# A change to a kernel

A Trainium2 kernel in raw Bass. Each change is traced through the code before it is run; then its result is given, and at the end why.

## The inputs

From the reference program:

~~~python
D_MODEL = 1024
BATCH = 1
SEQ = 256
DEPTH = 2
DEC_BATCH = 1
DEC_SEQ = 64
PAST_LEN = 512
CHUNK = 64
EPS = 1e-6
NEG_INF = -1e30
POOL_WINDOWS = (2, 4, 8, 16)
POOL_GROUPS = 4
POOL_GROUP_DIM = D_MODEL // 8
POOL_WIDTH = POOL_GROUPS * POOL_GROUP_DIM
POOL_HIST = 16 - 1
SWA_HEADS = 8
SWA_KV_HEADS = 2
SWA_HEAD_DIM = 64
SWA_GROUP = SWA_HEADS // SWA_KV_HEADS
SWA_WIDTH = SWA_HEADS * SWA_HEAD_DIM
SWA_KV_WIDTH = SWA_KV_HEADS * SWA_HEAD_DIM
WINDOW = 128
WINDOW_CHUNKS = WINDOW // CHUNK
BAND = WINDOW + CHUNK
NUM_BUCKETS = 32
MAX_DISTANCE = 128
MLA_HEADS = 8
MLA_NOPE_DIM = 64
MLA_ROPE_DIM = 32
MLA_QK_DIM = MLA_NOPE_DIM + MLA_ROPE_DIM
MLA_V_DIM = 64
MLA_Q_LORA = 384
MLA_KV_LORA = 256
MLA_WIDTH = MLA_HEADS * MLA_V_DIM
ROPE_THETA = 10000.0
Q_BLOCK = 128
N_BRANCH = 3
D_FF = -(-8 * D_MODEL // (3 * 256)) * 256
OFF_SWA_Q = POOL_WIDTH
OFF_SWA_K = OFF_SWA_Q + SWA_WIDTH
OFF_SWA_V = OFF_SWA_K + SWA_KV_WIDTH
OFF_MLA_Q = OFF_SWA_V + SWA_KV_WIDTH
~~~

The reference program's inputs, by name, type and shape:

~~~text
x_prompt: float32 [1, 256, 1024]
x_sample: float32 [1, 64, 1024]
cache_mla_latent: float32 [2, 1, 512, 256]
cache_mla_krope: float32 [2, 1, 512, 32]
cache_swa_k: float32 [2, 1, 128, 2, 64]
cache_swa_v: float32 [2, 1, 128, 2, 64]
state_pool: float32 [2, 1, 15, 512]
rel_bias: float32 [32, 8]
norm_mix: float32 [2, 1024]
w_in: float32 [2, 1024, 5024]
pool_w: float32 [2, 4, 128, 128]
pool_scale: float32 [2, 512]
swa_q_norm: float32 [2, 64]
swa_k_norm: float32 [2, 64]
swa_sink: float32 [2, 8]
mla_q_norm: float32 [2, 384]
mla_w_qup: float32 [2, 384, 768]
mla_kv_norm: float32 [2, 256]
mla_w_kvup: float32 [2, 256, 1024]
mla_qk_q_norm: float32 [2, 96]
mla_qk_k_norm: float32 [2, 96]
w_branch_pool: float32 [2, 512, 1024]
w_branch_swa: float32 [2, 512, 1024]
w_branch_mla: float32 [2, 512, 1024]
w_out: float32 [2, 1024, 1024]
norm_ffn: float32 [2, 1024]
w_gate_up: float32 [2, 1024, 5632]
w_down: float32 [2, 2816, 1024]
~~~

## The kernel

This version passes the check below. Parts that the changes do not touch are left out, as marked.

~~~python
import math
from contextlib import ExitStack
import concourse.bass as bass
import numpy as np
from concourse import mybir
F32 = mybir.dt.float32
F32R = mybir.dt.float32r
ALU = mybir.AluOpType
ACT = mybir.ActivationFunctionType
AX = mybir.AxisListType
ds = bass.ds
DEPTH, D, SEQ, DEC, PAST = 2, 1024, 256, 64, 512
T = SEQ + DEC
KC = D // 128
DFF = 2816
FC = DFF // 128
EPS = 1e-6
CHUNK, WINDOW, BAND = 64, 128, 192
MH, QK, NOPE, ROPE = 8, 96, 64, 32
ROWS = NOPE + 2 * ROPE
NKEY = SEQ + DEC + PAST
KP = NKEY // 2
SK = (DEC + PAST) // 2
KB = -(-NKEY // 128)
# ... lines 25 to 28 left out
U_KVK, U_KVV, U_KV, U_KR, U_QL, U_POOL, U_SK, U_SV, U_SQ, U_PW, U_QUP, U_GATE, U_MERGE, U_OUT, U_FFN, U_DOWN = (
    0, 1, 2, 4, 5, 8, 12, 13, 14, 18, 19, 22, 46, 58, 66, 110)
NU = 132
# ... lines 32 to 38 stand in the diff
QT = 6
ITEMS, SW_ITEMS = 9, 5
BR_GATES = 12
# ... lines 42 to 58 left out
TABLE = ((0, 0, 64, 32), (0, 32, 64, 32), (0, 96, 64, 32), (1, 32, 96, 32),
# ... lines 60 to 62 left out
VSLOT = (3, 4, 5, 6, 0, 1, 2)
HALF = 64
LATENTS = (((0, 128), (128, 256), (256, PAST)), ((0, 128), (128, PAST)))
CKV0 = (0, 4)
def fresh(kb):
    return slice(0 if kb < KB - 1 else HALF, 128)
# ... lines 69 to 75 left out
class Signals:
    def __init__(self, sem):
        self.x_in = [sem(f"x_in{i}") for i in range(3)]
        self.warm_zero = sem("warm_zero")
        self.par_in = sem("par_in")
# ... lines 81 to 89 left out
        self.mix_split = sem("mix_split")
        self.sum_high = sem("sum_high")
        self.swk_low = sem("swk_low")
        self.rstd_ready = sem("rstd_ready")
        self.cache_lat = [sem(f"cache_lat{i}") for i in range(3)]
        self.first_high = sem("first_high")
        self.first_low = sem("first_low")
        self.cache_kr = sem("cache_kr")
        self.cache_k = sem("cache_k")
        self.cache_v = sem("cache_v")
        self.cache_hist = sem("cache_hist")
        self.brel_mm = sem("brel_mm")
# ... lines 102 to 118 left out
        self.kn_full = sem("kn_full")
        self.v_full = sem("v_full")
        self.k_square = sem("k_square")
        self.k_ssq = sem("k_ssq")
        self.k_std = sem("k_std")
        self.k_recip = sem("k_recip")
        self.kn_ready = sem("kn_ready")
        self.kn_rope = sem("kn_rope")
        self.v_ready = sem("v_ready")
        self.kt_full = sem("kt_full")
# ... lines 129 to 143 left out
        self.ckv_cache_high = sem("ckv_cache_high")
# ... lines 145 to 159 left out
        self.q_plain = sem("q_plain")
        self.q_sine = sem("q_sine")
        self.q_pair = sem("q_pair")
# ... lines 163 to 168 stand in the diff
        self.s_sub = sem("s_sub")
        self.p_ready = sem("p_ready")
        self.p_norm = sem("p_norm")
# ... lines 172 to 195 left out
def trunk(nc, w_all, x_in, par_in, cst_in, rb_in, oh_in, lat_in, kr_in, swk_in, swv_in, hist_in,
          y_out, lat_out, kr_out, k_out, v_out, pool_out, scratch):
    base = [(nc.sbuf_base + 63) // 64 * 64]
    def at(name, shape, dt, offset):
        return nc.alloc_sbuf_tensor_at(name, shape, dt, offset=offset)
# ... lines 201 to 238 left out
    Kt = sb("Kt", [ROWS, MH, NKEY])
    V = sb("V", [128, 7, 512])
    rQ = base[0]
    Q = sb("Q", [ROWS, MH, T])
# ... lines 243 to 246 left out
    base[0] = rz + 10240
    Kn = at("Kn", [128, 2, MH, ROWS], F32, rz)
    sqn = at("sqn", [128, 2, 512], F32, rz + 2 * MH * ROWS * 4)
# ... lines 250 to 255 stand in the diff
    PTm = at("PTm", [128, 1280], F32, rz + 1408 * 4)
    Vz = at("Vz", [128, 512], F32, rz + (1408 + 1280) * 4)
    BH = at("BH", [128, KC, T], F32R, r1)
# ... lines 259 to 271 left out
    ckvH = at("ckvH", [128, 2, NKEY], F32R, o)
# ... lines 273 to 277 left out
    ckv = at("ckv", [128, 2, NKEY], F32, o)
# ... lines 279 to 282 left out
    WKH = at("WKH", [128, 2, 1024], F32R, o)
    WKL = at("WKL", [128, 2, 1024], F32R, o + 8192)
# ... lines 285 to 298 left out
    rk = at("rk", [128, KB, MH], F32, o + 2 * KB * ROPE * 4 + KB * MH * 4)
# ... lines 300 to 309 left out
    psum = nc.alloc_psum_tensor("psum", [128, 8, 512], F32)
# ... lines 311 to 315 left out
    def kbank(kb):
        return 4 + 2 * (kb % 2)
# ... lines 318 to 322 left out
    def col(c, l, rows=slice(0, 128), n=1):
# ... lines 324 to 331 left out
    def used(l, u):
        if u >= U_DOWN:
            half, i = divmod(u - U_DOWN, FC // 2)
# ... lines 335 to 394 left out
    def _(sp):
        lat = lat_in[0:1].rearrange("a p c n -> (a p) c n")
        sp.dma_start(raw[:, U_KVV, :], w_all[stored(U_KVV)]).then_inc(raw_ready[U_KVV], 16)
        sp.dma_start(raw[:, U_KVK, :], w_all[stored(U_KVK)]).then_inc(raw_ready[U_KVK], 16)
# ... lines 399 to 408 stand in the diff
        sp.dma_start(X[:, 4:8, :], x_in[:, 4:8, :]).then_inc(s.x_in[2], 16)
        sp.dma_start(raw[:, 3, :], w_all[stored(3)]).then_inc(raw_ready[3], 16)
        sp.dma_start(rb[:], rb_in).then_inc(s.rb_in, 16)
        sp.dma_start(onehot[:], oh_in).then_inc(s.rb_in, 16)
        sp.dma_start(cst[:, S_COR:S_OWN], cst_in[:, K_COR:K_COR + 66]).then_inc(s.cst_in, 16)
        sp.dma_start(cos[64:96, :], cst_in[64:96, K_TAB:K_TAB + T]).then_inc(s.cst_in, 16)
        sp.dma_start(sin[96:128, :], cst_in[96:128, K_TAB:K_TAB + T]).then_inc(s.cst_in, 16)
        for i in range(1, EARLY):
            for q in range(RING):
                sp.wait_ge(s.split_ready, i * RING + (q - RING + 1) + (i * RING + q in (U_QUP + 4, U_QUP + 5)))
                sp.dma_start(raw[:, q, :], w_all[stored(i * RING + q)]).then_inc(raw_ready[q], 16)
# ... lines 420 to 422 left out
                if 4 <= n < 12:
                    table, row, at_row, rows = TABLE[n - 4]
                    sp.dma_start((cos, sin)[table][row:row + rows, :],
                                 cst_in[at_row:at_row + rows, K_TAB:K_TAB + T]).then_inc(s.tab_in, 16)
                if n < 8:
                    if n == 0:
                        sp.wait_ge(s.brel_copied, 1)
                    sp.dma_start(scratch.rearrange("h (q r) -> h q r", r=257)[n:n + 1, :, 0:255],
                                 brel[n:n + 1, None, 0:255].to_broadcast([1, 64, 255])).then_inc(s.brel_out, 16)
                    continue
                n -= 8
                if n == 0:
                    sp.wait_ge(s.brel_out, 128)
                kv, t = divmod(n, 4)
                src = scratch[n, 63:63 + 64 * 256].rearrange("(q r) -> q r", q=64)[:, 0:BAND]
                sp.dma_start(bias[t % 2 * 64:t % 2 * 64 + 64, 2 * kv + t // 2, :], src).then_inc(s.bias_in, 16)
        for l in range(DEPTH):
            if l > 0:
                for u in range(l * NU, l * NU + EARLY * RING):
                    sp.wait_ge(s.split_ready, u - RING + 1 + (u % NU in (U_QUP + 4, U_QUP + 5)))
                    sp.dma_start(raw[:, u % RING, :], w_all[stored(u)]).then_inc(raw_ready[u % RING], 16)
            with sp.Fori(l * NU // RING + EARLY, (l + 1) * NU // RING) as i:
                for q in range(RING):
                    sp.wait_ge(s.split_ready, i * RING + (q - RING + 1))
                    sp.dma_start(raw[:, q, :], w_all[ds(i * RING + q, 1)].rearrange("a p n -> (a p) n")) \
                        .then_inc(raw_ready[q], 16)
        for k in range(KC):
            sp.wait_ge(s.x_ready, 16 * DEPTH + k + 1)
            sp.dma_start(y_out[:, k:k + 1, :], X[:, k:k + 1, :]).then_inc(s.y_done, 16)
        sp.wait_ge(s.y_done, 16 * KC)
        sp.wait_ge(s.out_lat, 16 * DEPTH)
# ... lines 454 to 456 left out
    def _(pe):
        mm = nc.tensor.matmul
# ... lines 459 to 512 left out
        def stat_mix(l, which):
# ... lines 514 to 521 left out
            for n in range(direct):
                pe.wait_ge(s.sq_ready, KC - direct + n + 1)
                mm(psum[:, b, 0:T], ones, SQ[:, (KC - direct + n) % 4, :], start=n == 0, stop=False).then_inc(s.sq_used, 1)
            mm(psum[:, b, 0:T], ones, ssum[:], start=False, stop=True).then_inc(s.stat_full, 1)
# ... lines 526 to 536 left out
        def rope_columns(l):
            open_tile(l, T_KR)
            pe.wait_ge(s.split_ready, l * NU + U_KR + 1)
            for k in range(KC):
                half = slice(k % 2 * 64, k % 2 * 64 + 64)
                last = mm(psum[half, tbank(T_KR), 0:T], WF[:, k, :], X[:, k, :], start=k < 2, stop=k >= KC - 2)
            last.then_inc(s.tile_full, 1)
        def key_rows(l, kb):
# ... lines 545 to 549 left out
            elif kb == 1:
                pe.wait_ge(s.x_ready, 16 * l + 7)
                pe.wait_ge(s.ckv_ready, CKV0[l] + 2)
            elif kb == CACHED:
                pe.wait_ge(s.tile_free, l * NT + T_QL + 2)
                pe.wait_ge(s.ckv_ready, CKV0[l] + len(LATENTS[l]) + 1)
            elif kb != CACHED + 1:
                pe.wait_ge(s.kn_ready, l * KB + kb - 1)
            if kb == 2:
                pe.wait_ge(s.ckv_ready, CKV0[l] + len(LATENTS[l]))
# ... lines 560 to 565 stand in the diff
                mm(out, ckvH[:, c, keys], wh[:, c], start=c == 0, stop=False)
                mm(out, ckvL[:, c, keys], wh[:, c], start=False, stop=False)
            if kb == 0 and l > 0:
                pe.wait_ge(s.split_ready, l * NU + U_KVK + 1)
            for c in range(2):
                if l == kb == 0:
                    pe.wait_ge(s.split_ready if c else s.first_low, 2 if c else 3)
                last = mm(out, ckvH[:, c, keys], wl[:, c], start=False, stop=c == 1)
            last.then_inc(s.kn_full, 1)
        def value_rows(l, kb):
# ... lines 576 to 578 left out
            elif kb == 0:
                pe.wait_ge(s.high_ready, l * NU + U_KVV + 1)
                pe.wait_ge(s.x_ready, 16 * l + 6)
            elif kb == 1:
                pe.wait_ge(s.x_ready, 16 * l + 8)
            elif kb == CACHED:
                pe.wait_ge(s.tile_free, l * NT + T_QL + 3)
            elif kb != CACHED + 1:
# ... lines 587 to 592 stand in the diff
                mm(out, ckvH[:, c, keys], WKH[:, U_KVV, c * 512:c * 512 + 512], start=c == 0, stop=False)
                mm(out, ckvL[:, c, keys], WKH[:, U_KVV, c * 512:c * 512 + 512], start=False, stop=False)
            if kb == 0 and l > 0:
                pe.wait_ge(s.split_ready, l * NU + U_KVV + 1)
            for c in range(2):
                if l == kb == 0:
                    pe.wait_ge(s.first_low, 1 + c)
                last = mm(out, ckvH[:, c, keys], WKL[:, U_KVV, c * 512:c * 512 + 512], start=False, stop=c == 1)
            last.then_inc(s.v_full, 1)
        def turn_keys(l, kb):
            pe.wait_ge(s.kn_rope, l * KB + kb + 1)
            pe.wait_ge(s.kn_ready, l * KB + kb + 1)
            for h in range(MH):
                if kb > 0 and h % 4 == 0:
                    if h == 0:
                        pe.wait_ge(s.kt_act, l * KB + kb)
                    else:
                        pe.wait_ge(s.kt_dve, l * KB + kb)
                last = nc.tensor.transpose(psum[:, h // 4, (h % 4) * 128:(h % 4) * 128 + 128], Kn[:, kb % 2, h, :], ident)
                if h % 4 == 3:
                    last.then_inc(s.kt_full, 1)
        def scores(l, i, part=0):
            if i == 0:
                pe.wait_ge(s.kt_act, l * KB + KB)
                pe.wait_ge(s.kt_dve, l * KB + KB)
# ... lines 618 to 620 left out
            if i == SW_ITEMS and part == 0:
                pe.wait_ge(s.tile_free, l * NT + T_Q + MH)
                pe.wait_ge(s.q_pair, 4 * l + 4)
            if i < 5:
                k0, nk, _, _, _ = SWA[i]
                for tp in range(2):
                    for h in range(2):
                        for kv in range(2):
                            rows, half = slice(kv * 64, kv * 64 + 64), slice(h * 64, h * 64 + 64)
# ... lines 630 to 679 left out
        def values(l, i):
# ... lines 681 to 687 left out
            if i < 5:
# ... lines 689 to 696 left out
                else:
                    pe.wait_ge(s.pt_copied_act, l * ITEMS + i + 1)
                    for tp in range(2):
                        rows = slice(tp * 64, tp * 64 + 64)
# ... lines 701 to 709 left out
            else:
# ... lines 711 to 715 left out
                rows = [slice(0, 64), slice(64, 128)]
# ... lines 717 to 756 left out
        for l in range(DEPTH):
# ... lines 758 to 768 left out
            if l == 0:
                pe.wait_ge(s.rb_in, 32)
                pe.wait_ge(s.kr_square, 1)
                mm(psum[0:8, 3, 256:512], rb[:], onehot[:], start=True, stop=True).then_inc(s.brel_mm, 1)
# ... lines 773 to 785 left out
            for kb in range(CACHED, KB):
                key_rows(l, kb)
                value_rows(l, kb)
                if kb > CACHED:
                    turn_keys(l, kb - 1)
            for q in range(10):
                dense(l, U_POOL + q, T_POOL + q)
                if q == 7:
# ... lines 794 to 801 stand in the diff
            for half in range(2):
                t = T_TV + half
                open_tile(l, t)
                for e, c0 in enumerate((VBLK[0:3], VBLK[3:5])[half]):
# ... lines 806 to 808 left out
            for tp in range(2):
                pe.wait_ge(s.sq_swq, 4 * l + 2 * tp + 2)
                for i in range(SW_ITEMS):
                    c = 32 + 4 * i + tp
                    for h in range(2):
                        half = slice(h * 64, h * 64 + 64)
# ... lines 815 to 826 left out
            for q in range(QT):
# ... lines 828 to 834 left out
                last.then_inc(s.tile_full, 1 if q < QT - 1 else MH - QT + 1)
# ... lines 836 to 904 left out
    def _(act):
        A = nc.scalar.activation
        def high(l, u):
# ... lines 908 to 917 left out
            nc.scalar.copy(home(u)[0], raw[:, u % RING, :]).then_inc(s.high_ready, 2 if u == U_QL else 1)
        def rope_half(l):
            act.wait_ge(s.tile_full, l * NT + T_KR + 1)
            nc.scalar.copy(krt[64:128, 1, :], psum[0:64, tbank(T_KR), 0:T]).then_inc(s.kr_half, 1)
        def cached_first(l):
            lat = lat_in[ds(l, 1)].rearrange("a p c n -> (a p) c n")
            act.dma_start(ckv[:, :, T:T + 128], lat[:, :, 0:128]).then_inc(s.cache_lat[0], 16)
            act.dma_start(krT[64:96, T:NKEY], kr_in[ds(l, 1)].rearrange("a p n -> (a p) n")).then_inc(s.cache_kr, 16)
        def cached_rest(l):
            lat = lat_in[ds(l, 1)].rearrange("a p c n -> (a p) c n")
            act.dma_start(ckv[:, :, T + 128:NKEY], lat[:, :, 128:PAST]).then_inc(s.cache_lat[1], 16)
        def cached_high(l, part):
            keys = slice(*(T + c for c in LATENTS[l][part]))
            act.wait_ge(s.cache_lat[part], 16 * l + 16)
            nc.scalar.copy(ckvH[:, :, keys], ckv[:, :, keys]).then_inc(s.ckv_cache_high, 1)
        def norm_chunk(l, which, k, high=True, square=True):
            if high:
                act.wait_ge(s.x_ready, 16 * l + 8 * which + k + 1)
                A(AH[:, k, :], X[:, k, :], ACT.Copy, scale=col((C_MIX, C_FFN)[which] + k, l)).then_inc(s.h_high, 1)
            if square:
                if k >= 4:
                    act.wait_ge(s.sq_used, 16 * l + 8 * which + k - 3)
                A(SQ[:, k % 4, :], X[:, k, :], ACT.Square).then_inc(s.sq_ready, 1)
# ... lines 941 to 946 left out
        def root(l, n, rows, width, count, e=eps):
# ... lines 948 to 953 left out
            A(stdk[0:rows, n % 2, 0:width], psum[0:rows, sbank(idx), 0:width], ACT.Sqrt, scale=1.0 / count,
              bias=e[0:rows]).then_inc(s.std_ready, 1)
        def rope_rows(l, part):
            b0, b1 = ((0, CACHED), (CACHED, KB))[part]
            act.wait_ge(s.kr_turned, 2 * l + part + 1)
            src = psum[:, 3, :].rearrange("p (b d) -> p b d", d=128)[:, 0:b1 - b0, 64:96]
            nc.scalar.copy(krn[:, b0:b1, :], src).then_inc(s.kr_rows, 1)
# ... lines 961 to 972 stand in the diff
                act.wait_ge(s.kr_mean, 2 * l + (1 if kb == 0 else 2))
            act.wait_ge(s.k_ssq, l * KB + kb + 1)
            A(rk[:, kb, :], ssq[:, kb, :], ACT.Sqrt, scale=1.0 / QK, bias=krm[:, 1, kb:kb + 1]).then_inc(s.k_std, 1)
        def key_columns(l, kb):
            r0 = fresh(kb).start
            if kb == 0:
                act.wait_ge(s.gains, l + 1)
            act.wait_ge(s.kt_full, 2 * (l * KB + kb) + 1)
            A(Kt[:, 0:4, KEY0[kb] + r0:KEY0[kb] + 128],
              psum[:, 0, :].rearrange("p (h n) -> p h n", h=4)[:, :, r0:128], ACT.Copy,
              scale=kgain[:]).then_inc(s.kt_act, 1)
        def query_pair(l, n):
# ... lines 985 to 988 left out
            nc.scalar.copy(Q[NOPE:ROWS, 2 * n + 1, :], Q[NOPE:ROWS, 2 * n, :]).then_inc(s.q_pair, 1)
        def root_stream(l, which):
            idx = 0 if which == 0 else NSTAT - 1
            act.wait_ge(s.stat_full, l * NSTAT + idx + 1)
            A(stdk[:, 0, 0:T], psum[:, sbank(idx), 0:T], ACT.Sqrt, scale=1.0 / D, bias=eps).then_inc(s.std_ready, 1)
        def gate_tanh(l, g):
            act.wait_ge(s.tile_free, l * NT + gate_tile(g) + 1)
            A(G[:, g, :], G[:, g, :], ACT.Tanh, scale=0.5).then_inc(s.gate_ready, 1)
# ... lines 997 to 1013 left out
        def turned(l, i):
            act.wait_ge(s.pt_full, l * ITEMS + i + 1)
            if i < 2:
                nc.scalar.copy(PTs[:, 256:512], psum[:, 3, 0:256]).then_inc(s.pt_copied_act, 1)
                return
            if i < SW_ITEMS:
                nc.scalar.copy(P2[:], psum[:, 3, 0:256]).then_inc(s.pt_copied_act, 1)
                return
            nc.scalar.copy(PTm[:, 768:1280], psum[:, 2, :]).then_inc(s.pt_copied_act, 1)
        def branch_high(l, i):
# ... lines 1024 to 1029 left out
            nc.scalar.copy(yAH[:, i - 1, :], psum[:, tbank(item_tile(i)), 0:T]).then_inc(s.ya_high, 1)
# ... lines 1031 to 1034 left out
        def ffn_pair(l, j, p, first=False):
            for q in (2 * p, 2 * p + 1):
# ... lines 1037 to 1039 left out
                else:
# ... lines 1041 to 1043 left out
                    nc.scalar.copy(WH[:, u % RING, :], raw[:, u % RING, :]).then_inc(s.high_ready, 1)
                if q == 2 * p:
# ... lines 1046 to 1048 left out
                    A(fth[:, p, :], fa[:, p, :], ACT.Tanh, scale=0.5).then_inc(s.th_ready, 1)
        act.dma_start(ckv[:, :, T:T + 128], lat_in[0:1].rearrange("a p c n -> (a p) c n")[:, :, 0:128]) \
            .then_inc(s.cache_lat[0], 16)
# ... lines 1052 to 1058 stand in the diff
            nc.scalar.copy(WKH[:, U_KVV, half], raw[:, U_KVV, half]).then_inc(s.first_high, 1)
        act.wait_ge(raw_ready[U_KVK], 16)
        for c in range(2):
            kh, kr = (w.rearrange("k (p c n) -> k c p n", p=4, c=2)[:, c] for w in (WKH[:, U_KVK, :], raw[:, U_KVK, :]))
            nc.scalar.copy(kh, kr).then_inc(s.high_ready if c else s.first_high, 2 if c else 1)
        cached_high(0, 1)
        for l in range(DEPTH):
            if l > 0:
                for k in range(4, KC):
                    norm_chunk(l, 0, k, square=False)
            for kb in range(CACHED):
# ... lines 1070 to 1076 left out
                    value_copy(l, kb)
                if kb == 0:
                    rope_rows(l, 0)
# ... lines 1080 to 1095 stand in the diff
                elif kb < 2:
                    norm_chunk(l, 0, 4 + 2 * kb, high=False)
                    norm_chunk(l, 0, 5 + 2 * kb, high=False)
                elif kb == 2:
                    high(l, U_KV + 1)
            if l == 0:
                act.wait_ge(s.x_in[2], 16)
                for k in range(4, KC):
                    norm_chunk(l, 0, k, square=False)
                for k in range(KC):
                    norm_chunk(l, 0, k, high=False)
# ... lines 1107 to 1121 left out
            A(SQ[:, 0:2, :], kvr[:], ACT.Square).then_inc(s.sq_kv, 1)
            root(l, N_KV, 128, T, 256)
            high(l, U_POOL)
            act.wait_ge(s.stat_applied, l * NNORM + N_KV + 1)
            nc.scalar.copy(ckvH[:, 0, 0:T], ckv[:, 0, 0:T]).then_inc(s.ckv_high, 1)
# ... lines 1127 to 1132 stand in the diff
            high(l, U_POOL + 1)
            for kb in range(CACHED, KB):
                key_square(l, kb)
                value_copy(l, kb)
                key_root(l, kb)
                if kb > CACHED:
                    key_columns(l, kb - 1)
                else:
                    act.wait_ge(s.tile_free, l * NT + T_QL + 3)
                    A(SQ[:, 0:3, :], qlr[:], ACT.Square).then_inc(s.sq_q, 1)
            act.dma_start(full[:, :, HIST + SEQ:2 * HIST + SEQ],
# ... lines 1144 to 1150 stand in the diff
                    window_query(l, 3)
                if q < 9:
                    high(l, U_POOL + q + 1 + LEAD)
                if q == 5:
# ... lines 1155 to 1159 left out
                    A(SQ[:, 3, 0:SEQ], kT[:, 0:SEQ], ACT.Square)
                    A(SQ[:, 3, SEQ:T], kT[:, 384:448], ACT.Square)
                    A(sumH[:, 0:SEQ], kT[:, 0:SEQ], ACT.Square)
                    A(sumH[:, SEQ:T], kT[:, 384:448], ACT.Square).then_inc(s.sq_swk, 1)
# ... lines 1164 to 1166 left out
                    for e, c0 in ((0, 128), (1, 320)):
                        act.dma_start(v_out[ds(l * 2 + e, 1)].rearrange("a p n -> (a p) n"),
                                      vT[:, c0:c0 + WINDOW]).then_inc(s.out_rest, 16)
# ... lines 1170 to 1175 stand in the diff
                    act.wait_ge(s.d_ready, 4 * l + q - 3)
                    nc.scalar.copy(dH[:, q - 4, :], tR[:, (q - 4) % 3, :]).then_inc(s.d_high, 1)
                if 6 <= q < 9:
# ... lines 1179 to 1181 left out
            nc.scalar.copy(Vs[:, 3:5, :], p[:, 0:256].rearrange("p (e c) -> p e c", e=2))
            nc.scalar.copy(V2[0:64, 2, :], p[64:128, 128:256])
            nc.scalar.copy(V2[64:128, 2, :], p[0:64, 0:128]).then_inc(s.tv_copied, 1)
            act.wait_ge(s.swq_stat, 2 * l + 2)
            A(rw[:], psum[:, 3, 32:52], ACT.Sqrt, scale=1.0, bias=eps64).then_inc(s.swq_root, 1)
            for g in range(4):
                act.wait_ge(s.tile_full, l * NT + T_PY + g + 1)
                A(yPH[:, g, :], psum[:, tbank(T_PY + g), 0:T], ACT.Copy, scale=col(C_PS + g, l)).then_inc(s.yp_high, 1)
# ... lines 1190 to 1204 left out
            for g in range(2):
# ... lines 1206 to 1213 left out
                for h in range(4 * g, 4 * g + 4):
# ... lines 1215 to 1217 left out
                    A(sqm[:, h % 4, :], Q[:, h, :], ACT.Square).then_inc(s.sq_mq, 1)
# ... lines 1219 to 1252 left out
            for r in range(4):
# ... lines 1254 to 1260 left out
                for q in range(2):
                    m = 2 * r + q
                    act.wait_ge(s.msum_ready, 8 * l + m + 1)
                    A(BH[:, m, :], msum[:, q, :], ACT.Copy, scale=0.5).then_inc(s.m_high, 1)
# ... lines 1265 to 1290 left out
    def _(dve):
        v = nc.vector
        TT, STT = v.tensor_tensor, v.scalar_tensor_tensor
# ... lines 1294 to 1298 left out
        def low(l, u):
            wh, wl = home(u)
            dve.wait_ge(s.high_ready, l * NU + u + 1)
            if u == U_QUP:
                for (out, src), (high, _) in zip(qup_pieces(u, raw, WL), qup_pieces(u, raw, WH)):
                    ins = TT(out, src, high.bitcast(F32), ALU.subtract)
                ins.then_inc(s.split_ready, 1)
                return
            TT(wl, raw[:, u % RING, :], wh.bitcast(F32), ALU.subtract).then_inc(s.split_ready, 1)
        def cached_low(l, part):
            keys = slice(*(T + c for c in LATENTS[l][part]))
            dve.wait_ge(s.ckv_cache_high, len(LATENTS[0]) * l + part + 1)
            TT(ckvL[:, :, keys], ckv[:, :, keys], ckvH[:, :, keys].bitcast(F32), ALU.subtract).then_inc(s.ckv_ready, 1)
        def full_tile(l, t):
            dve.wait_ge(s.tile_full, l * NT + t + 1)
            return psum[:, tbank(t), :]
        def scaled(l, t, out):
            p = full_tile(l, t)
            TT(out, p[:, 0:T], rstd[:], ALU.mult).then_inc(s.tile_free, 1)
        def norm_low(l, which, k):
            dve.wait_ge(s.h_high, 16 * l + 8 * which + k + 1)
            STT(AL[:, k, :], X[:, k, :], col((C_MIX, C_FFN)[which] + k, l), AH[:, k, :].bitcast(F32),
                ALU.mult, ALU.subtract).then_inc(s.h_ready, 1)
# ... lines 1322 to 1325 left out
        def recip(l, n, rows, width):
            dve.wait_ge(s.std_ready, l * NSTAT + n + 2)
            r = stdk[0:rows, n % 2, 0:width]
            link(l, v.reciprocal(r, r))
            return r
        def rope_mean(l, part):
            b = (slice(0, CACHED), slice(CACHED, KB))[part]
            dve.wait_ge(s.kr_square, 2 * l + part + 1)
            v.tensor_reduce(krm[:, 0, b], krs[:, b, :], AX.X, ALU.add).then_inc(s.kr_sum, 1)
# ... lines 1335 to 1353 stand in the diff
                dve.wait_ge(s.gains, l + 1)
            dve.wait_ge(s.kt_full, 2 * (l * KB + kb) + 2)
            v.tensor_scalar(Kt[:, 4:8, KEY0[kb] + r0:KEY0[kb] + 128],
                            psum[:, 1, :].rearrange("p (h n) -> p h n", h=4)[:, :, r0:128],
                            kgain[:], None, ALU.mult).then_inc(s.kt_dve, 1)
        def merged_low(l, m):
            dve.wait_ge(s.m_high, 8 * l + m + 1)
            STT(BL[:, m, :], msum[:, m % 2, :], 0.5, BH[:, m, :].bitcast(F32), ALU.mult, ALU.subtract) \
# ... lines 1362 to 1372 left out
        def gate_out(l, g):
            p = full_tile(l, gate_tile(g))
            TT(G[:, g, :], p[:, 0:T], rstd[:], ALU.mult).then_inc(s.tile_free, 1)
        def softmax_start(l, i):
            dve.wait_ge(s.s_full, l * ITEMS + i + 1)
            if i < 5:
# ... lines 1379 to 1388 left out
                TT(small[:, 8:12], sink, small[:, 24:28], ALU.subtract).then_inc(s.s_sub, 1)
# ... lines 1390 to 1421 left out
        def branch_out(l, b, m):
# ... lines 1423 to 1425 left out
            STT(G_, G_, 1.0, p[:, 0:T], ALU.add, ALU.mult).then_inc(s.tile_free, 1)
        def query_rope(l, r):
# ... lines 1428 to 1430 left out
            for c in range(4):
                src, dst = (slice(32 * b, 32 * b + 32) for b in (c, c ^ 1))
# ... lines 1433 to 1436 left out
            for c in range(2):
                half = slice(64 * c, 64 * c + 64)
                ins = TT(Q[NOPE:ROWS, 4 * r + 2 * c, :], p[half, 0:T], ssum[half], ALU.add)
                ins.then_inc(s.tile_free if c else s.q_turned, 1)
        def ffn_product(l, j, f_off):
# ... lines 1442 to 1444 left out
            STT(fp[:, p, :], fth[:, p, :], 1.0, fab[:, p, :], ALU.add, ALU.mult).then_inc(s.fp_ready, 1)
        def ffn_low(l, j, f_off):
            dve.wait_ge(s.fp_ready, l * FC + j * 2 + (f_off + 1))
            dve.wait_ge(s.act_high, l * FC + j * 2 + (f_off + 1))
            STT(actL[:, ds(j * 2 + f_off, 1), :].rearrange("p a n -> p (a n)"), fp[:, f_off % 2, :], 0.5,
                actH[:, ds(j * 2 + f_off, 1), :].rearrange("p a n -> p (a n)").bitcast(F32),
                ALU.mult, ALU.subtract).then_inc(s.act_ready, 1)
        def ffn_pair(l, j, p, first=False):
# ... lines 1453 to 1455 left out
            for q, out in ((2 * p, fa), (2 * p + 1, fb)):
                u = U_FFN + q + LEAD
                dve.wait_ge(s.high_ready, l * NU + j * 4 + (u + 1))
                TT(WL[:, u % RING, :], raw[:, u % RING, :], WH[:, u % RING, :].bitcast(F32), ALU.subtract) \
# ... lines 1460 to 1463 left out
                TT(out[:, p, :], psum[:, tbank(T_FFN + q), 0:T], rstd[:], ALU.mult).then_inc(s.tile_free, 1)
# ... lines 1465 to 1467 left out
        v.memset(ones, 1.0).then_inc(s.flat_made, 1)
        for h in range(2):
            rows = slice(64 * h, 64 * h + 64)
# ... lines 1471 to 1476 stand in the diff
            dve.wait_ge(s.first_high, 1 + c)
            TT(WKL[:, U_KVV, half], raw[:, U_KVV, half], WKH[:, U_KVV, half].bitcast(F32), ALU.subtract) \
                .then_inc(s.first_low, 1)
        for c in range(2):
            kl, kr, kh = (w.rearrange("k (p c n) -> k c p n", p=4, c=2)[:, c]
                          for w in (WKL[:, U_KVK, :], raw[:, U_KVK, :], WKH[:, U_KVK, :]))
# ... lines 1483 to 1485 left out
            TT(kl, kr, kh.bitcast(F32), ALU.subtract).then_inc(s.split_ready if c else s.first_low, 2 if c else 1)
        cached_low(0, 1)
        for l in range(DEPTH):
            step[0] = 0
            for kb in range(CACHED):
# ... lines 1491 to 1493 left out
                if kb == 0:
                    dve.wait_ge(s.par_in, 16)
                    TT(kgain[0:QK], col(C_GK, l, slice(0, QK)), col(C_GQ, l, slice(0, QK)), ALU.mult)
                    dve.wait_ge(s.gains_in, 32)
# ... lines 1498 to 1509 stand in the diff
                    norm_low(l, 0, 5 + 2 * (kb // 3))
            if l == 0:
                dve.wait_ge(s.brel_mm, 1)
                v.tensor_copy(brel[:], psum[0:8, 3, 256:512]).then_inc(s.brel_copied, 1)
                for k in range(4, KC):
                    norm_low(l, 0, k)
            key_columns(l, CACHED - 1)
            dve.wait_ge(raw_ready[U_KR % RING], (l * (NU // RING) + U_KR // RING + 1) * 16)
            TT(WF[:], raw[:, U_KR % RING, :].rearrange("p (k c) -> p k c", k=KC)[:, :, 0:64],
               col(C_MIX, l, n=KC)[:, :, None].to_broadcast([128, KC, 64]), ALU.mult).then_inc(s.split_ready, 1)
# ... lines 1520 to 1528 left out
            TT(krt[64:128, 0, :], p[64:128, 0:T], krt[64:128, 1, :], ALU.add).then_inc(s.tile_free, 1)
            dve.wait_ge(s.tile_free, l * NT + T_KR + 1)
            link(l, TT(krt[64:128, 0, :], krt[64:128, 0, :], rstd[64:128], ALU.mult))
            TT(krt[64:96, 1, :], krt[64:96, 0, :], cos[64:96], ALU.mult)
            link(l, TT(krt[64:96, 2, :], krt[96:128, 0, :], sin[96:128], ALU.mult))
            TT(krT[64:96, 0:T], krt[64:96, 1, :], krt[64:96, 2, :], ALU.add).then_inc(s.kr_ready, 1)
            r = recip(l, N_KV, 128, T)
            STT(ckv[:, 0, 0:T], kvr[:, 0, :], col(C_MKV, l), r, ALU.mult, ALU.mult).then_inc(s.stat_applied, 1)
            STT(ckv[:, 1, 0:T], kvr[:, 1, :], col(C_MKV + 1, l), r, ALU.mult, ALU.mult).then_inc(s.ckv_second, 1)
            scaled(l, T_QL, qlr[:, 0, :])
            for c in range(2):
                dve.wait_ge(s.ckv_high, 2 * l + c + 1)
# ... lines 1541 to 1546 stand in the diff
                key_scale(l, kb)
                if kb > CACHED:
                    key_columns(l, kb - 1)
            for q in range(10):
                if q < 4:
# ... lines 1552 to 1554 left out
                    TT(full[:, q, HIST:HIST + SEQ], p[:, 0:SEQ], rstd[:, 0:SEQ], ALU.mult)
                    TT(full[:, q, 2 * HIST + SEQ:FULLW], p[:, SEQ:T], rstd[:, SEQ:T], ALU.mult) \
                        .then_inc(s.tile_free, 1)
                elif q < 6:
                    out = kT if q == 4 else vT
                    p = full_tile(l, T_POOL + q)
                    TT(out[:, 0:SEQ], p[:, 0:SEQ], rstd[:, 0:SEQ], ALU.mult)
# ... lines 1562 to 1569 stand in the diff
                    ins.then_inc(s.stat_applied, 1)
                    dve.wait_ge(s.split_ready, l * NU + U_POOL + LEAD + 1)
                if q < 8:
# ... lines 1573 to 1583 left out
                if q == 5:
                    dve.wait_ge(s.sq_swk, l + 1)
                    TT(sumL[:], SQ[:, 3, :], sumH[:].bitcast(F32), ALU.subtract).then_inc(s.swk_low, 1)
                    v.memset(V[0:HALF, VSLOT[KB - 1], :], 0.0).then_inc(s.pad_rows, 1)
                if q == 1:
                    dve.wait_ge(s.cq_high, l + 1)
                    TT(cqL[:], qlr[:], cqH[:].bitcast(F32), ALU.subtract).then_inc(s.cq_ready, 3)
                if 5 <= q < 9:
                    g = q - 5
                    dve.wait_ge(s.d_high, 4 * l + g + 1)
                    TT(dL[:, g, :], tR[:, g % 3, :], dH[:, g, :].bitcast(F32), ALU.subtract).then_inc(s.d_low, 1)
                if q == 8:
                    recip(l, N_SWK, 128, T)
                if q == 9 and l == 0:
                    v.tensor_reduce(rq[:, 0:1], ident[:, 0:64], AX.X, ALU.add).then_inc(s.own_parts, 1)
                    for e in range(2):
                        v.tensor_reduce(rq[:, 1 + e:2 + e],
                                        ident[:, 64:128].rearrange("p (x y m) -> p x y m", x=2, y=2)[:, :, e, :],
                                        AX.XY, ALU.add).then_inc(s.own_parts, 1)
                    dve.wait_ge(s.own_parts, 3)
                    TT(own, rq[:, 1:3], rq[:, 0:1].to_broadcast([128, 2]), ALU.add).then_inc(s.own_ready, 1)
# ... lines 1605 to 1608 left out
            for g in range(4):
                dve.wait_ge(s.yp_high, 4 * l + g + 1)
                STT(yPL[:, g, :], psum[:, tbank(T_PY + g), 0:T], col(C_PS + g, l), yPH[:, g, :].bitcast(F32),
                    ALU.mult, ALU.subtract).then_inc(s.tile_free, 1)
# ... lines 1613 to 1698 left out
    def _(pool):
# ... lines 1700 to 1705 left out
        def sum_squares(l, which, k0=1, k1=KC):
# ... lines 1707 to 1741 left out
        def rope_keys(l, kb):
            if kb in (0, CACHED):
                pool.wait_ge(s.kr_rows, 2 * l + (1 if kb == 0 else 2))
            if kb >= 2:
                pool.wait_ge(s.kt_full, 2 * (l * KB + kb) - 2)
            pool.wait_ge(s.k_recip, l * KB + kb + 1)
            groups = Kn[:, kb % 2, :, :].rearrange("p (i e) (g d) -> p i (e g) d", e=2, d=ROPE // 2)
            scale = rk[:, kb, :].rearrange("p (i e) -> p i e", e=2)
            for a, at_heads in enumerate((slice(4, 16, 11), slice(6, 14, 7))):
                ins = g_.tensor_tensor(groups[:, :, at_heads, :],
                                       krn[:, kb:kb + 1, None, a * 16:a * 16 + 16].to_broadcast([128, MH // 2, 2, 16]),
                                       scale[:, :, :, None].to_broadcast([128, MH // 2, 2, 16]), ALU.mult)
# ... lines 1754 to 1758 left out
        for l in range(DEPTH):
            step[0] = 0
            if l > 0:
                pool.wait_ge(s.down_full, 8 * l)
            g_.memset(Kn[:, :, :, NOPE:ROWS], 0.0).then_inc(s.kn_zero, 1)
# ... lines 1764 to 1777 stand in the diff
            if l == 0:
                sum_squares(l, 0, 1, KC - 2)
            else:
                split_mix(l, 0)
            pool.wait_ge(s.sq_kv, l + 1)
            g_.tensor_tensor(SQ[:, 0, :], SQ[:, 0, :], SQ[:, 1, :], ALU.add).then_inc(s.kv_sum, 1)
            pool.wait_ge(s.split_ready, l * NU + U_POOL + 1)
            low(l, U_POOL + 1)
            for kb in range(CACHED, KB):
                rope_keys(l, kb)
# ... lines 1788 to 1794 stand in the diff
            pool.wait_ge(s.cache_hist, 16 * l + 16)
            for g in range(4):
                pool.wait_ge(s.tile_free, l * NT + T_POOL + g + 1)
# ... lines 1798 to 1801 left out
                src = full[:, g, :]
                for e in range(g + 1):
# ... lines 1804 to 1807 left out
                    src = out
# ... lines 1809 to 1814 left out
            g_.tensor_tensor(Vz[:], V[:, 0, :], blk[:, 0:1].to_broadcast([128, 512]), ALU.mult).then_inc(s.own_rows, 1)
            for j in range(4):
# ... lines 1817 to 1820 left out
                for m in (2 * j, 2 * j + 1):
                    pool.wait_ge(s.tile_free, l * NT + branch_tile(1, m) + 1)
                    g_.tensor_tensor(G[:, m, :], G[:, m, :], G[:, 8 + m, :], ALU.add).then_inc(s.gsum_ready, 1)
            for m in range(KC):
# ... lines 1825 to 1828 left out
                g_.tensor_tensor(msum[:, m % 2, :], mt[:, m % 2, :], G[:, m, :], ALU.add).then_inc(s.msum_ready, 1)
# ... lines 1830 to 1839 left out
def kernel(x_prompt, x_sample, cache_mla_latent, cache_mla_krope, cache_swa_k, cache_swa_v,
# ... lines 1841 to 1860 left out
    for l in range(DEPTH):
        wi = a32(w_in)[l]
        part = [wi[:, off[i]:off[i + 1]] for i in range(8)]
# ... lines 1864 to 1950 left out
    lat = res["lat_out"].transpose(0, 2, 1, 3).reshape(DEPTH, 256, T).transpose(0, 2, 1)[:, None]
# ... lines 1952 to 1958 left out
~~~

## The check

Each version is built for the chip and then run in the instruction-level simulator with its race detector on. The run must end, and the outputs must be finite and agree with the reference within bounds. A version can fail by a data race, a semaphore race, a deadlock, NaN or inf, wrong values, a read of memory that it has not written, or a refusal by the build. The simulator fills memory that was never written with NaN and refuses most reads of bytes that still belong to an earlier tile.

## Change 1, to the kernel above

~~~diff
--- before.py
+++ after.py
@@ -32,7 +32,7 @@
 RING = 4
 LEAD = 3
 EARLY = 7
-WARM = 3
+WARM = 4
 T_KV, T_KR, T_QL, T_POOL, T_SK, T_SV, T_SQ, T_TV, T_PY, T_Q, T_ATT, T_MERGE, T_FFN = (
     0, 2, 3, 6, 10, 11, 12, 16, 18, 22, 30, 71, 87)
 NT = 131
@@ -163,6 +163,11 @@
         self.q_turned = sem("q_turned")
         self.hist_zero = sem("hist_zero")
         self.pad_rows = sem("pad_rows")
+        self.half_k = sem("half_k")
+        self.half_v = sem("half_v")
+        self.half_sum = sem("half_sum")
+        self.both_high = sem("both_high")
+        self.both_ready = sem("both_ready")
         self.own_rows = sem("own_rows")
         self.tv_copied = sem("tv_copied")
         self.s_full = sem("s_full")
@@ -250,6 +255,9 @@
     Vs = sb("Vs", [128, 5, 128])
     kT = sb("kT", [128, 448])
     qsr = at("qsr", [128, 4, T], F32, rQ)
+    Ks = at("Ks", [128, 512], F32, rQ)
+    Vt = at("Vt", [128, 512], F32, rQ + 512 * 4)
+    both = at("both", [128, 2, 128], F32R, rQ + 7 * T * 4)
     kvr = at("kvr", [128, 2, T], F32, rQ)
     qlr = at("qlr", [128, 3, T], F32, rQ + 4 * T * 4)
     Pm = at("Pm", [128, 1280], F32, rz)
@@ -399,10 +407,10 @@
         sp.dma_start(ckv[:, :, T + 128:T + 256], lat[:, :, 128:256]).then_inc(s.cache_lat[1], 16)
         sp.dma_start(cst[:, K_ID:K_ID + 128], cst_in[:, K_ID:K_ID + 128]).then_inc(s.id_in, 16)
         sp.dma_start(par[:, 0:DEPTH * NPAR], par_in).then_inc(s.par_in, 16)
-        sp.dma_start(ckv[:, :, T + 256:NKEY], lat[:, :, 256:PAST]).then_inc(s.cache_lat[2], 16)
         gain_pairs = par_in.rearrange("p (l c) -> p l c", c=NPAR)[:, :, C_GQ:C_GQ + 2]
         for row, at_row in ((96, 80), (112, 64)):
             sp.dma_start(gains[row:row + 16], gain_pairs[at_row:at_row + 16]).then_inc(s.gains_in, 16)
+        sp.dma_start(ckv[:, :, T + 256:NKEY], lat[:, :, 256:PAST]).then_inc(s.cache_lat[2], 16)
         sp.dma_start(X[:, 0:2, :], x_in[:, 0:2, :]).then_inc(s.x_in[0], 16)
         sp.dma_start(raw[:, 2, :], w_all[stored(2)]).then_inc(raw_ready[2], 16)
         sp.dma_start(X[:, 2:4, :], x_in[:, 2:4, :]).then_inc(s.x_in[1], 16)
@@ -560,6 +568,13 @@
             out = psum[:, kbank(kb), :]
             keys = slice(KEY0[kb], KEY0[kb] + 128)
             wh, wl = (w[:, U_KVK, :].rearrange("k (p c n) -> k c p n", p=4, c=2) for w in (WKH, WKL))
+            if kb == KB - 1:
+                pe.wait_ge(s.both_ready, l + 1)
+                for c in range(2):
+                    mm(out, both[:, c, :], wh[:, c], start=c == 0, stop=False)
+                    last = mm(out, both[:, c, :], wl[:, c], start=False, stop=c == 1)
+                last.then_inc(s.kn_full, 1)
+                return
             for c in range(2):
                 if l == kb == 0:
                     pe.wait_ge(s.high_ready if c else s.first_high, 2 if c else 3)
@@ -587,6 +602,12 @@
                 pe.wait_ge(s.v_ready, l * KB + kb - 1)
             out = psum[:, kbank(kb) + 1, :]
             keys = slice(KEY0[kb], KEY0[kb] + 128)
+            if kb == KB - 1:
+                for c in range(2):
+                    mm(out, both[:, c, :], WKH[:, U_KVV, c * 512:c * 512 + 512], start=c == 0, stop=False)
+                    last = mm(out, both[:, c, :], WKL[:, U_KVV, c * 512:c * 512 + 512], start=False, stop=c == 1)
+                last.then_inc(s.v_full, 1)
+                return
             for c in range(2):
                 if l == kb == 0:
                     pe.wait_ge(s.first_high, 1 + c)
@@ -794,8 +815,9 @@
                     pe.wait_ge(s.kr_square, 2 * l + 2)
                     pe.wait_ge(s.brel_copied, 1)
                     stat_one(l, N_SWK, s.swk_low, l + 1, blkR)
+                if q == 1:
+                    turn_keys(l, KB - 1)
                 if q == 0:
-                    turn_keys(l, KB - 1)
                     stat_one(l, N_Q, s.q_sum, l + 1, onesR)
             pe.wait_ge(s.tile_free, l * NT + T_SV + 1)
             pe.wait_ge(s.cache_v, 16 * l + 16)
@@ -961,12 +983,21 @@
             A(krs[:, b0:b1, :], src, ACT.Square).then_inc(s.kr_square, 1)
         def key_square(l, kb):
             act.wait_ge(s.kn_full, l * KB + kb + 1)
+            if kb == KB - 1:
+                nc.scalar.copy(Ks[HALF:128, :], psum[0:HALF, kbank(kb), :]).then_inc(s.half_k, 1)
+                act.wait_ge(s.half_sum, l + 1)
+                act.wait_ge(s.k_ssq, l * KB + kb - 1)
+                A(sqn[HALF:128, kb % 2, :], Ks[HALF:128, :], ACT.Square).then_inc(s.k_square, 1)
+                return
             if kb >= 2:
                 act.wait_ge(s.k_ssq, l * KB + kb - 1)
             A(sqn[:, kb % 2, :], psum[:, kbank(kb), :], ACT.Square).then_inc(s.k_square, 1)
         def value_copy(l, kb):
             rows = fresh(kb)
             act.wait_ge(s.v_full, l * KB + kb + 1)
+            if kb == KB - 1:
+                nc.scalar.copy(Vt[HALF:128, :], psum[0:HALF, kbank(kb) + 1, :]).then_inc(s.half_v, 1)
+                return
             nc.scalar.copy(V[rows, VSLOT[kb], :], psum[rows, kbank(kb) + 1, :]).then_inc(s.v_ready, 1)
         def key_root(l, kb):
             if kb in (0, CACHED):
@@ -1052,7 +1083,6 @@
         act.dma_start(krT[64:96, T:NKEY], kr_in[0:1].rearrange("a p n -> (a p) n")).then_inc(s.cache_kr, 16)
         act.wait_ge(s.warm_zero, 1)
         A(small[:, 31:32], ssum[:, 0:1], ACT.Sqrt)
-        cached_high(0, 0)
         act.wait_ge(raw_ready[U_KVV], 16)
         for c in range(2):
             half = slice(512 * c, 512 * c + 512)
@@ -1080,16 +1110,16 @@
                     if l == 0:
                         cached_high(0, 2)
                 key_root(l, kb)
-                if l == kb == 0:
-                    act.wait_ge(s.par_in, 16)
-                    act.wait_ge(s.x_in[0], 16)
-                    norm_chunk(l, 0, 0, square=False)
                 if kb > 0:
                     key_columns(l, kb - 1)
                 if l == 0:
                     if kb == 1:
+                        act.wait_ge(s.par_in, 16)
+                        act.wait_ge(s.x_in[0], 16)
+                        norm_chunk(l, 0, 0, square=False)
+                    elif kb == 2:
                         norm_chunk(l, 0, 1, square=False)
-                    elif kb == 2:
+                    elif kb == 3:
                         act.wait_ge(s.x_in[1], 16)
                         norm_chunk(l, 0, 2, square=False)
                         norm_chunk(l, 0, 3, square=False)
@@ -1127,6 +1157,7 @@
             act.wait_ge(s.ckv_second, l + 1)
             nc.scalar.copy(ckvH[:, 1, 0:T], ckv[:, 1, 0:T]).then_inc(s.ckv_high, 1)
             rope_rows(l, 1)
+            nc.scalar.copy(both[:, :, 0:HALF], ckv[:, :, T - HALF:T]).then_inc(s.both_high, 1)
             act.dma_start(lay(lat_out).rearrange("a p c n -> (a p) c n"), ckv[:, :, 0:T]).then_inc(s.out_lat, 16)
             act.wait_ge(s.kr_ready, l + 1)
             act.dma_start(lay(kr_out).rearrange("a p n -> (a p) n"), krT[64:96, 0:T]).then_inc(s.out_rest, 16)
@@ -1144,7 +1175,6 @@
                           lay(hist_in).rearrange("a p g n -> (a p) g n")).then_inc(s.cache_hist, 16)
             act.dma_start(vT[:, 256:384], lay(swv_in).rearrange("a p n -> (a p) n")).then_inc(s.cache_v, 16)
             high(l, 10)
-            key_columns(l, KB - 1)
             high(l, U_POOL + LEAD)
             for q in range(10):
                 if q == 9:
@@ -1170,6 +1200,7 @@
                 if q == 0:
                     root(l, N_Q, 128, T, 384)
                 if q == 1:
+                    key_columns(l, KB - 1)
                     act.wait_ge(s.stat_applied, l * NNORM + N_Q + 1)
                     nc.scalar.copy(cqH[:], qlr[:]).then_inc(s.cq_high, 1)
                 if 4 <= q < 8:
@@ -1335,19 +1366,28 @@
             dve.wait_ge(s.kr_sum, 2 * l + part + 1)
             v.tensor_scalar(krm[:, 1, b], krm[:, 0, b], 1.0 / QK, EPS, ALU.mult, ALU.add).then_inc(s.kr_mean, 1)
         def key_scale(l, kb):
+            if kb == KB - 1:
+                dve.wait_ge(s.half_k, l + 1)
+                TT(Ks[HALF:128, :], psum[HALF:128, kbank(kb), :], Ks[HALF:128, :], ALU.add).then_inc(s.half_sum, 1)
             dve.wait_ge(s.k_square, l * KB + kb + 1)
             v.tensor_reduce(ssq[:, kb, :], sqn[:, kb % 2, :].rearrange("p (h d) -> p h d", h=MH), AX.X, ALU.add) \
                 .then_inc(s.k_ssq, 1)
             if kb in (0, CACHED):
                 rope_mean(l, 0 if kb == 0 else 1)
-            if l == 0 and kb == 2:
+            if l == 0 and kb == 3:
                 dve.wait_ge(s.split_ready, U_KV + 1)
                 low(l, U_KV + 1)
+            if kb == KB - 1:
+                dve.wait_ge(s.half_v, l + 1)
+                TT(V[HALF:128, VSLOT[kb], :], psum[HALF:128, kbank(kb) + 1, :], Vt[HALF:128, :], ALU.add) \
+                    .then_inc(s.v_ready, 1)
             dve.wait_ge(s.k_std, l * KB + kb + 1)
             v.reciprocal(rk[:, kb, :], rk[:, kb, :]).then_inc(s.k_recip, 1)
             dve.wait_ge(s.k_recip, l * KB + kb + 1)
-            TT(Kn[:, kb % 2, :, 0:NOPE], psum[:, kbank(kb), :].rearrange("p (h d) -> p h d", h=MH),
-               rk[:, kb, :, None].to_broadcast([128, MH, NOPE]), ALU.mult).then_inc(s.kn_ready, 1)
+            rows = fresh(kb)
+            src = psum[:, kbank(kb), :] if kb < KB - 1 else Ks[rows, :]
+            TT(Kn[rows, kb % 2, :, 0:NOPE], src.rearrange("p (h d) -> p h d", h=MH),
+               rk[rows, kb, :, None].to_broadcast([128 - rows.start, MH, NOPE]), ALU.mult).then_inc(s.kn_ready, 1)
         def key_columns(l, kb):
             r0 = fresh(kb).start
             if kb == 0:
@@ -1471,6 +1511,8 @@
             v.memset(blk[rows, 64 * h:64 * h + 64], 1.0).then_inc(s.flat_made, 1)
             v.memset(blk[rows, 64 - 64 * h:128 - 64 * h], 0.0).then_inc(s.flat_made, 1)
         v.memset(par[:, DEPTH * NPAR:(DEPTH + 1) * NPAR], 0.0).then_inc(s.x_ready, KC)
+        dve.wait_ge(s.cache_lat[0], 16)
+        v.tensor_copy(ckvH[:, :, T:T + 128], ckv[:, :, T:T + 128]).then_inc(s.ckv_cache_high, 1)
         cached_low(0, 0)
         for c in range(2):
             half = slice(512 * c, 512 * c + 512)
@@ -1498,12 +1540,13 @@
                     TT(kgain[QK:ROWS], gains[QK:ROWS, l, 1:2], gains[QK:ROWS, l, 0:1], ALU.mult).then_inc(s.gains, 1)
                 if kb > 0:
                     key_columns(l, kb - 1)
-                if l == 0 and kb < 2:
-                    norm_low(l, 0, kb)
-                elif l == 0 and kb == 2:
+                if l == 0 and kb == 2:
+                    norm_low(l, 0, 0)
+                    norm_low(l, 0, 1)
+                elif l == 0 and kb == 3:
                     norm_low(l, 0, 2)
                     norm_low(l, 0, 3)
-                elif kb == 2:
+                elif l > 0 and kb == 2:
                     low(l, U_KV + 1)
                 elif l > 0 and kb in (0, 3):
                     norm_low(l, 0, 4 + 2 * (kb // 3))
@@ -1541,6 +1584,9 @@
                 ins = TT(ckvL[:, c, 0:T], ckv[:, c, 0:T], ckvH[:, c, 0:T].bitcast(F32), ALU.subtract)
             ins.then_inc(s.ckv_ready, 1)
             scaled(l, T_QL + 1, qlr[:, 1, :])
+            dve.wait_ge(s.both_high, l + 1)
+            TT(both[:, :, HALF:128], ckv[:, :, T - HALF:T], both[:, :, 0:HALF].bitcast(F32), ALU.subtract) \
+                .then_inc(s.both_ready, 1)
             low(l, U_POOL)
             scaled(l, T_QL + 2, qlr[:, 2, :])
             for kb in range(CACHED, KB):
@@ -1562,8 +1608,9 @@
                     TT(out[:, 384:448], p[:, SEQ:T], rstd[:, SEQ:T], ALU.mult).then_inc(s.tile_free, 1)
                 else:
                     scaled(l, T_POOL + q, qsr[:, q - 6, :])
+                if q == 1:
+                    key_columns(l, KB - 1)
                 if q == 0:
-                    key_columns(l, KB - 1)
                     r = recip(l, N_Q, 128, T)
                     for c in range(3):
                         ins = STT(qlr[:, c, :], qlr[:, c, :], col(C_MQ + c, l), r, ALU.mult, ALU.mult)
@@ -1764,14 +1811,14 @@
             pool.wait_ge(s.kn_zero, l + 1)
             for kb in range(CACHED):
                 rope_keys(l, kb)
-                if l == 0 and kb < 2:
-                    half = slice(512 * kb, 512 * kb + 512)
-                    if kb == 0:
+                if l == 0 and 1 <= kb < 3:
+                    half = slice(512 * kb - 512, 512 * kb)
+                    if kb == 1:
                         pool.wait_ge(s.high_ready, U_KV + 1)
                         pool.wait_ge(s.split_ready, U_KV)
                     ins = g_.tensor_tensor(WL[:, U_KV, half], raw[:, U_KV, half], WH[:, U_KV, half].bitcast(F32),
                                            ALU.subtract)
-                    if kb == 1:
+                    if kb == 2:
                         ins.then_inc(s.split_ready, 1)
                 if l > 0 and 1 <= kb < 3:
                     sum_squares(l, 0, 2 + 2 * kb, 4 + 2 * kb)
@@ -1788,7 +1835,7 @@
                 if kb == CACHED + 1:
                     sum_query_squares(l)
             low(l, U_POOL + 2)
-            pool.wait_ge(s.kt_full, 2 * (l * KB + KB))
+            pool.wait_ge(s.v_full, l * KB + KB)
             g_.memset(full[:, :, 0:HIST], 0.0).then_inc(s.hist_zero, 1)
             low(l, U_POOL + LEAD)
             pool.wait_ge(s.hist_zero, l + 1)
~~~

### Trace

1. The diff, in order.
- WARM goes 3 → 4; its uses are left out.
- Five new semaphores: half_k, half_v, half_sum, both_high, both_ready.
- Ks, Vt and `both` are placed inside the Q region at rQ.
- SP issues the cache_lat[2] DMA after the gains DMAs.
- PE: block 6 (KB-1) of keys and values multiplies `both` in place of ckvH and ckvL.
- PE: `turn_keys(l, KB - 1)` moves from q=0 to q=1.
- ACT: block 6 copies half of each PSUM bank to Ks and Vt.
- ACT: `cached_high(0, 0)` is removed, norm_chunk calls move one block later, the high part of `both` is written, and `key_columns(l, KB - 1)` moves to q=1.
- DVE: key_scale adds the halves, a tensor_copy replaces the removed ACT copy, norm_low calls move later, the low part of `both` is written, and key_columns moves to q=1.
- Pool: the U_KV split moves to kb=1,2, and the wait before the `full` memset becomes v_full.

2. Space. T=320, so Q spans 8·320·4 = 10240 bytes. Ks is 0..2048, Vt 2048..4096, kvr 0..2560, qsr 0..5120, qlr 5120..8960, and `both` is 8960..9984. qlr and `both` do not meet. Could Ks overwrite a live kvr? ACT writes Ks after kn_full of block 6, which follows both_ready, which DVE signals after its reads of kvr. ACT's own Square of kvr comes before its copy to `both`, whose both_high DVE waits for before both_ready. These overlays are ordered.

3. Arithmetic of block 6. NKEY=832, KB=7, and fresh(6) is rows 64..127. `both` holds the high parts in columns 0..63 and the low parts in 64..127 of tokens 256..319. PSUM rows 0..63 become H·(wh+wl), rows 64..127 become L·(wh+wl). ACT moves rows 0..63 to Ks[64:128], and DVE adds PSUM rows 64..127. The sum is the full product. Rows 0..63 of sqn slot 0 and of Kn slot 0's columns 0:NOPE keep block 4's finite values, and Kt takes only columns r0=64 onward. No unwritten bytes are read here. DVE takes one PSUM input, as the Trainium skill's PSUM page requires.

4. Banks. kbank(6)=4. ACT reads bank 4 before half_k, DVE after it; bank 5 is read by ACT before half_v and by DVE after it. Can a later dense tile overwrite bank 4 or 5 early? tbank is left out, but the waits on T_QL+2 and T_QL+3 ahead of banks 4 and 5 suggest tiles cycle over 4..7, so q=0 takes 6, q=1 takes 7, q=2 takes 4. turn_keys(5) waits for kn_rope of block 5, which follows k_recip and k_std; ACT's key_root comes after value_copy(5), so bank 7 is drained before q=1. turn_keys(6) at q=1 waits for kn_ready=7, after both DVE reads, before q=2. Under that mapping the order holds.

5. Deadlock at q=1. PE's dense q=1 precedes turn_keys(6). That needs kn_rope 7 from Pool, kn_ready 7 from DVE before its q loop, and kt_act and kt_dve at 6 from key_columns(5). All are issued earlier on their queues. DVE and ACT then wait for kt_full 14 and 13 at their q=1. No cycle appears. stat_one(N_Q) now goes first and needs q_sum, which Pool issues after block 5.

6. Multi-engine counters. v_ready now has ACT for blocks 0..5 and DVE for block 6. DVE's increment follows `dve.wait_ge(s.half_v, l + 1)`, an ACT increment issued after ACT's value copies, so it cannot overtake them. split_ready: Pool's U_KV half increments after `pool.wait_ge(s.split_ready, U_KV)`, and DVE's U_KV+1 waits for `U_KV + 1` first. Those are chained.

7. ckv_cache_high. Formerly all its increments came from ACT in queue order. Now DVE runs `v.tensor_copy(ckvH[:, :, T:T + 128], ...).then_inc(s.ckv_cache_high, 1)` and then `cached_low(0, 0)`, which waits for 1. ACT still runs `cached_high(0, 1)`, which also adds 1. What orders ACT's increment after DVE's? ACT's printed waits before it are warm_zero, raw_ready[U_KVV], raw_ready[U_KVK] and cache_lat[1]. ACT's copies between them signal first_high and high_ready and wait for nothing from DVE. DVE's copy waits only for cache_lat[0].

8. Could the DMAs supply the order? cache_lat[0] is issued by ACT, the weights and cache_lat[1] by SP. The Trainium skill's DMA page states that DMAs are not ordered by queue or engine, only by completion semaphores; ACT does not wait for cache_lat[0]. So ACT may reach its increment first, with the value at 1 while DVE's copy is still running. `dve.wait_ge(s.ckv_cache_high, 1)` can then be met by ACT's increment, and DVE reads ckvH columns T..T+127 behind its own unfinished copy. The Trainium skill's VectorE page states that the pipeline drain does not make a same-engine read-after-write safe. The wait for 1 has two possible increments, so this stays open.

9. WARM. If the left-out lines set n = (i - WARM)·RING + q with EARLY=7, the 16 values of n would shrink to 12 and bias loads would be missing; if WARM counts warm-up matmuls, nothing breaks. The printed lines do not decide it.

10. Pool's memset of `full` after v_full instead of kt_full: ACT's DMA into another part of `full` was already issued without waiting for block 6's kt_full, and v_full covers PE's reads of the latent and `both`. The exact overlay is left out; nothing printed shows a conflict.

11. Weighing. The block 6 rewrite and the q=1 moves are closed by their waits. The unchained increments on ckv_cache_high are visible, sit at the very start of layer 0, and match a semaphore race, with a possible data race behind it. The expected timing may make DVE first, but nothing orders it. The forecast is a semaphore race, with WARM as a lesser uncertainty.

Verdict before the run: it fails with a semaphore race (chance of passing: 20 in 100).

### Result

The version failed with a semaphore race.

~~~text
SemaphoreRace: Activation (I-6543) increments semaphore 170:ckv_cache_high from 1 to 2 and is not ordered after DVE (I-8130)'s wait for it >= 1, which can be met by DVE (I-8128) (incremented it to 1) and also by this update: on hardware the wait may pass after either.
~~~

## Trying a fix

Step 7 already found this fault: Activation's increment of `ckv_cache_high` from 1 to 2 is `cached_high(0, 1)`, unchained to DVE's copy (I-8128) or its wait for >= 1 (I-8130). A repair must put that increment after DVE's first; a wait on ACT keeps both counts and the moved copy.

~~~diff
--- before.py
+++ after.py
@@ -1092,4 +1092,5 @@
             kh, kr = (w.rearrange("k (p c n) -> k c p n", p=4, c=2)[:, c] for w in (WKH[:, U_KVK, :], raw[:, U_KVK, :]))
             nc.scalar.copy(kh, kr).then_inc(s.high_ready if c else s.first_high, 2 if c else 1)
+        act.wait_ge(s.ckv_cache_high, 1)
         cached_high(0, 1)
         for l in range(DEPTH):
~~~

Before ACT adds its own count, only DVE can bring the semaphore to 1, so ACT's increment follows the one that DVE's wait counts. DVE's copy needs only `cache_lat[0]`, whose DMA ACT issued earlier, so no cycle appears. The later targets 2 and 3 stay. The main risk is a second fault hidden by the first, above all `WARM`, whose uses are left out; the printed chains otherwise hold, so a pass is more likely. Chance of passing: 80 in 100.

The patched version passed the check.

The pass confirms that ordering ACT's increment behind DVE's answers the message, and that the new wait makes no deadlock in this check; the patched version was not run on a chip. The patch cures the fault. The wait is not the only repair, though the try says that ACT's increment must follow DVE's first: a semaphore of its own for DVE's copy, waited on by `cached_low(0, 0)`, with the later counts lowered to match, would also leave that wait one possible increment. The patch gives up an overlap: ACT's `cached_high(0, 1)` and all that follows it on that queue now wait for DVE's copy. The block 6 rewrite, `WARM = 4` and DVE's copy stay.

## Why change 1 failed

An increment that a wait for at least a count did not count is safe when it is ordered after that wait, or after the increments that the wait counted. In the starting kernel ACT's one queue supplied the second order for every increment of `ckv_cache_high`; with the first one moved to DVE, nothing printed supplied either order.

A chip can be harmed, for the reasons in step 8: ACT may signal first, and DVE could then subtract stale `ckvH` (not run).

The trace in hindsight. Steps 7 and 8 decided it, and they hold: two engines increment `ckv_cache_high`, and no printed wait or DMA order joins them. Steps 4, 9 and 10 rested on left-out lines (`tbank`, the use of `WARM`, the layout of `full`) and said so. The patched version keeps `WARM = 4`, the block 6 rewrite and the `v_full` wait, so those doubts are settled for the simulator's check, not for the chip.

To carry over. When one of several increments of a semaphore moves to another engine, check that every later increment from the old engine is ordered after each wait it could meet, or after the increments which that wait counts; queue order no longer does this.
